# A change to a kernel

A Trainium2 kernel in raw Bass. Each change is traced through the code before it is run; then its result is given, and at the end why.

## The inputs

From the reference program:

~~~python
D_MODEL = 1024
BATCH = 1
SEQ = 512
DEPTH = 2
DEC_BATCH = 1
DEC_SEQ = 32
PAST_LEN = 512
CHUNK = 64
EPS = 1e-6
N_AB = (DEPTH + 1) // 2
N_C = DEPTH // 2
H_A = D_MODEL // 256
DK_A = 128
DV_A = 128
CONV_W = 4
A_QK = H_A * DK_A
A_V = H_A * DV_A
CONV_DIM = 2 * A_QK + A_V
H_B = D_MODEL // 256
HD_B = 128
B_W = H_B * HD_B
FOX_QBLK = 128
HQ_C = D_MODEL // 64
HKV_C = HQ_C // 4
G_C = HQ_C // HKV_C
HD_C = 64
WINDOW = 128
NB_C = WINDOW // CHUNK
H_X = 4
HD_X = 128
MEM_LEN = 256
D_FF = 4 * D_MODEL
AB_IN = CONV_DIM + A_V + 2 * H_A + 3 * B_W + H_B
AB_MIX = A_V + B_W
C_IN = (HQ_C + 2 * HKV_C) * HD_C
C_MIX = HQ_C * HD_C
kernel_name = 'hybrid_stream_gdn_fox_swa_step'
~~~

The reference program's inputs, by name, type and shape:

~~~text
x_prompt: float32 [1, 512, 1024]
mem_prompt: float32 [1, 256, 1024]
x_sample: float32 [1, 32, 1024]
state_gdn: float32 [1, 1, 4, 128, 128]
state_gdn_conv: float32 [1, 1, 3, 1536]
cache_fox_k: float32 [1, 1, 512, 4, 128]
cache_fox_v: float32 [1, 1, 512, 4, 128]
cache_fox_logf: float32 [1, 1, 512, 4]
cache_swa_k: float32 [1, 1, 128, 4, 64]
cache_swa_v: float32 [1, 1, 128, 4, 64]
cache_mem_k: float32 [2, 1, 256, 4, 128]
cache_mem_v: float32 [2, 1, 256, 4, 128]
g_mix: float32 [2, 1024]
w_in_ab: float32 [1, 1024, 3596]
conv_w_a: float32 [1, 4, 1536]
a_log_a: float32 [1, 4]
dt_bias_a: float32 [1, 4]
onorm_g_a: float32 [1, 128]
f_bias_b: float32 [1, 4]
w_out_ab: float32 [1, 1024, 1024]
w_in_c: float32 [1, 1024, 1536]
sinks_c: float32 [1, 16]
w_out_c: float32 [1, 1024, 1024]
g_mem: float32 [2, 1024]
w_xkv: float32 [2, 1024, 1024]
g_cross: float32 [2, 1024]
w_xq: float32 [2, 1024, 512]
w_xo: float32 [2, 512, 1024]
g_mlp: float32 [2, 1024]
w_up: float32 [2, 1024, 4096]
w_down: float32 [2, 4096, 1024]
g_final: float32 [1024]
~~~

## The kernel

This version passes the check below. Parts that the changes do not touch are left out, as marked.

~~~python
import concourse.bass as bass
from concourse import mybir
from contextlib import ExitStack
def build_program(nc, t):
    f32, f32r = mybir.dt.float32, mybir.dt.float32r
    ALU, ACT, AX = mybir.AluOpType, mybir.ActivationFunctionType, mybir.AxisListType
    D = t["x_prompt"].shape[2]
    NPT = t["x_prompt"].shape[1]
    NS = t["x_sample"].shape[1]
    N = NPT + NS
    HALF = N // 2
    KT = D // 128
# ... lines 13 to 24 left out
    TT = NPT // 128
    NTOK = TT + 1
    EPS = 1e-6
    BIG = 1e30
    TOK = [(j, 128 * j, 128) for j in range(TT)] + [(TT, NPT, NS)]
# ... lines 30 to 57 left out
    with ctx:
        def sem(name):
            return ctx.enter_context(nc.semaphore(name))
        cursor = [(nc.sbuf_base + 31) // 32 * 32]
        def place(name, shape, dt=f32, at=None):
            size = 4
            for n in shape[1:]:
                size *= n
            size = (size + 31) // 32 * 32
            if at is None:
                at = cursor[0]
                cursor[0] += size
            return nc.alloc_sbuf_tensor_at(name, shape, dt, offset=at)
# ... lines 71 to 73 left out
        xl_at = cursor[0]
        xl = place("xl", [128, KT, N], f32r)
        stage_at = cursor[0]
        stage = [place(f"stage{s}", [128, 2048]) for s in range(2)]
        wh = [place(f"wh{s}", [128, 2048], f32r) for s in range(2)]
        wl = [place(f"wl{s}", [128, 2048], f32r) for s in range(2)]
        rstd = place("rstd", [128, N])
# ... lines 81 to 86 left out
        ident = place("ident", [128, 128])
# ... lines 88 to 102 left out
        NROW = 9 * KT + CW * NCONV + 1
# ... lines 104 to 106 left out
        eps_col = place("eps_col", [128, 1])
# ... lines 108 to 115 left out
        token_rstd = place("token_rstd", [128, NTOK])
# ... lines 117 to 130 left out
        x_rows, par_rows, conv_rows = arena(("x_rows", [128, NTOK, D]), ("par_rows", [NROW, 128]),
# ... lines 132 to 195 left out
        S = delta_buf("S", [128, 4, H, 128])
# ... lines 197 to 224 left out
        assert 16 * QW <= 4128 and 2 * 4128 <= 16 * N
        PTQ = [place("PTQ0", [128, 2, 512], at=ARENA + 4 * (8 + HKV) * N), place("PTQ1", [128, 2, 512], at=upper_at)]
        assert 2 * 512 <= 2 * N and upper_at + 4 * 2 * 512 <= constants_end
        bias_q = place("bias_q", [128, HQ, 256], at=delta_at + 4 * H * N + 4 * 2 * D)
        assert HQ * 256 <= 2 * KT * MEM
        bias_s = place("bias_s", [128, HKV, WIN + NS], at=constants_end)
        assert HKV * (WIN + NS) <= len(LEVELS) * 128
        (kvT, kv_n, q_x, kxT, PTX, stack_x) = arena(
            ("kvT", [128, KT, MEM]), ("kv_n", [128, 2, D]), ("q_x", [128, H, N]),
            ("kxT", [128, H, MEM]), ("PTX", [128, 2, 5 * 128]), ("stack_x", [128, HD]))
        hh, hl, rel, hsq, dtmp = arena(
            ("hh", [128, KT, N], f32r), ("hl", [128, KT, N], f32r), ("rel", [128, 2, N]),
# ... lines 237 to 242 stand in the diff
        def column(row):
            return cols[:, row:row + 1]
        NORM_ROW = [0, 2, 4, 1, 3, 5, 6, 7, 8]
# ... lines 246 to 249 left out
        ONORM = 9 * KT + CW * NCONV
        w_loaded = [sem(f"w_loaded{s}") for s in range(2)]
        w_hi = sem("w_hi")
# ... lines 253 to 259 stand in the diff
        stat_done, rstd_ready = sem("stat_done"), sem("rstd_ready")
        act_step, dve_step = sem("act_step"), sem("dve_step")
        stored = sem("stored")
        relu_ready, hh_ready, hsq_ready, h_ready = (sem("relu_ready"), sem("hh_ready"), sem("hsq_ready"),
# ... lines 264 to 299 left out
        first_loaded, first_hi, first_lo, late_loaded = (sem("first_loaded"), sem("first_hi"), sem("first_lo"),
# ... lines 301 to 318 left out
        def fox_units():
            out = []
            for h in range(H):
                hd = slice(h * HD, (h + 1) * HD)
                for j, a, P in TOK[:TT]:
                    o = (slice(None), H + h, slice(a, a + P))
                    out.append(unit(kind="fox", P=P, q=[qb_f[:, h, a:a + P]], keys=[[(kb_f[:, h, 0:a + P], a + P)]],
                                    bias=nF[:, h, :], PT=PT0,
# ... lines 327 to 329 left out
            out.insert(2, unit(kind="fox", P=H * NS, stack=H, q=[qb_f[:, h, NPT:N] for h in range(H)],
                               keys=[[(kpT[:, h, :], PAST), (kb_f[:, h, NPT:N], NS)] for h in range(H)],
                               bias=nF_s[:, :], PT=PT0,
# ... lines 333 to 335 left out
        def cross_units():
            out = []
            for h in range(0, H, 2):
                for j, a, P in TOK[:TT]:
# ... lines 340 to 342 left out
                    out.append(unit(kind="cross", h=h, P=P, q=[q_x[:, g, a:a + P] for g in (h, h + 1)],
                                    keys=[[(kvT[:, g, :], MEM)] for g in (h, h + 1)], scale=1.0,
                                    PT=PTX, v=vv, D=HD, hi=xh[o], lo=xl[o]))
# ... lines 346 to 463 left out
            p = chunks_of(j)
            return list(zip(p, p[::-1]))
        MEM_PARTS = {4: (0, 1), 5: (2, 3, 4), 6: (5, 6, 7)}
# ... lines 467 to 472 stand in the diff
            if name in ("in_a", "in_b", "in_c", "mem0", "mem1", "xq0", "xq1", "out0", "out1"):
                w, c0 = {"in_a": (t["w_in_ab"][0], 0), "in_b": (t["w_in_ab"][0], 16 * 128 + 2 * H),
                         "in_c": (t["w_in_c"][0], 0), "mem": (t["w_xkv"][l], 0), "xq": (t["w_xq"][l], 0),
                         "out": (t["w_out_ab"][0] if l == 0 else t["w_out_c"][0], 0)}[
                             name if name in ("in_a", "in_b", "in_c") else name[:-1]]
                v = w.rearrange("(k p) n -> p k n", p=128)
                return lambda i: v[:, :, bass.ds(c0 + 256 * i, 256)]
            v = t["w_xo"][l].rearrange("(k p) n -> p k n", p=128)
            return lambda i: v[:, :, bass.ds(512 * i, 512)]
# ... lines 482 to 489 stand in the diff
                sp.dma_start(stage[slot][:, :].rearrange("p (k n) -> p k n", k=kt), source
                             ).then_inc(w_loaded[slot], 16)
            def first_pair(name, kt=KT):
# ... lines 493 to 495 left out
            def rest(name, kt=KT):
                p0, _, panels, _ = LIN[name]
                src = loads_of(name)
                if panels > 2:
                    with sp.Fori(1, panels // 2) as i:
# ... lines 501 to 529 left out
            sp.wait_ge(x_turned, KT)
            w = t["w_in_ab"][0].rearrange("(k p) n -> p k n", p=128)
            sp.dma_start(w_gate[:, :, 0:2 * H], w[:, :, 16 * 128:16 * 128 + 2 * H]).then_inc(gate_in, 16)
            sp.dma_start(w_gate[:, :, 2 * H:3 * H], w[:, :, w.shape[2] - H:w.shape[2]]).then_inc(gate_in, 16)
# ... lines 534 to 540 left out
            for dst, src_, signal in ((kp_rows, "cache_fox_k", kpast_in), (vp_n, "cache_fox_v", vpast_in)):
                if dst is kp_rows:
                    sp.wait_ge(w_lo, PIECES * LIN["out0"][0])
                else:
                    sp.wait_ge(product_done, LIN["out0"][1])
                sp.dma_start(dst[:, :, :], t[src_][0, 0].rearrange("(c p) h d -> p c (h d)", p=128)
                             ).then_inc(signal, 16)
            for j, a, P in TOK:
                sp.wait_ge(turn_act, NTOK + j + 1)
                dst = t["o_p_fox_v"][0, 0, a:a + P] if j < TT else t["o_s_fox_v"][0, 0]
                sp.dma_start(dst.rearrange("p h d -> p (h d)"), vb_n[0:P, j, :]).then_inc(v_stored, 16)
            sp.wait_ge(ol_ready, sum(GROUP["fox"]))
            first_pair("out0")
            sp.wait_ge(rec_dve, 2 * len(CHUNKS))
            sp.dma_start(t["o_p_gdn_state"][0, 0].rearrange("h k v -> k h v"), S[:, 0, :, :]).then_inc(state_stored, 16)
            sp.dma_start(t["o_s_gdn_state"][0, 0].rearrange("h k v -> k h v"), S[:, 3, :, :]).then_inc(state_stored, 16)
            sp.wait_ge(arena_free, 1)
            sp.wait_ge(state_stored, 32)
# ... lines 559 to 562 left out
            sp.wait_ge(drained, DRAINED["in_c"] + 4)
            sp.dma_start(kc_rows[:, :], t["cache_swa_k"][0, 0].rearrange("p h d -> p (h d)")).then_inc(swa_loaded, 16)
            sp.dma_start(vc_rows[:, :], t["cache_swa_v"][0, 0].rearrange("p h d -> p (h d)")).then_inc(swa_loaded, 16)
            memory_loads(1)
            for j in (TT - 1, TT):
                P, to = TOK[j][2], "p" if j < TT else "s"
                sp.wait_ge(rows_copied, 4)
                sp.dma_start(t[f"o_{to}_swa_v"][0, 0].rearrange("p h d -> p (h d)"), v_cn[0:P, j, :]
                             ).then_inc(swa_stored, 16)
                sp.wait_ge(past_copied, 1)
# ... lines 573 to 575 left out
            for j, a, P in TOK:
                sp.wait_ge(y_left, j + 1)
                sp.wait_ge(y_right, j + 1)
                sp.dma_start(t["o_y_prompt"][0, a:a + P, :] if j < TT else t["o_y_sample"][0], y_rows[0:P, j, :]
                             ).then_inc(y_stored, 16)
            sp.wait_ge(stored, 16 * STORES_TOTAL)
            sp.wait_ge(swa_stored, 16 * 4)
            sp.wait_ge(v_stored, 16 * NTOK)
            sp.wait_ge(y_stored, 16 * NTOK)
        @block.gpsimd
        def _(pool):
            n = [0]
            def step(inst):
                inst.then_inc(mask_done, 1)
                n[0] += 1
                pool.wait_ge(mask_done, n[0])
            def low_parts(s, need):
                pool.wait_ge(w_hi, need)
                for i in range(PIECES):
                    part = slice(i * 2048 // PIECES, (i + 1) * 2048 // PIECES)
                    pool.tensor_tensor(wl[s][:, part], stage[s][:, part], wh[s][:, part].bitcast(f32), ALU.subtract
                                       ).then_inc(w_lo, 1)
            def select(m, pattern, base, mult, op, fill):
                step(pool.affine_select(out=m, in_=m, pattern=pattern, base=base, channel_multiplier=mult,
                                        compare_op=op, fill=fill))
            for m, v in ((ident, 0.0), (ones, 1.0), (eps_col, EPS)):
# ... lines 602 to 613 stand in the diff
                step(pool.memset(m[:, :], v))
            step(pool.memset(level[:, :, :], 0.0))
            step(pool.memset(gates_raw[:, :, :], 0.0))
            step(pool.memset(chunk_rows[:, :, :], 0.0))
# ... lines 618 to 620 left out
            select(upper[:, :], [[1, NPT]], 0, -1, ALU.is_ge, 0.0)
# ... lines 622 to 632 left out
            for n_, s in enumerate(LEVELS):
                part = level[:, n_, :].rearrange("p (b r c) -> p b r c", r=2, c=s)[:, :, 1, :]
                step(pool.memset(part, 1.0))
            for n_, s in enumerate(LEVELS):
                part = level[:, n_, :].rearrange("p (b r c) -> p b r c", r=2, c=s)[:, :, 1, :]
# ... lines 638 to 642 left out
            for n_, s in enumerate(LEVELS):
                part = level[:, n_, :].rearrange("p (b r c) -> p b r c", r=2, c=s)[:, :, 1, :]
# ... lines 645 to 664 left out
            for what in DELTA:
                if what == ("inv", "uw", 0):
# ... lines 667 to 669 left out
                    for i in range(PIECES // 2, PIECES):
                        part = slice(i * 2048 // PIECES, (i + 1) * 2048 // PIECES)
                        pool.tensor_tensor(wl[0][:, part], stage[0][:, part], wh[0][:, part].bitcast(f32),
                                           ALU.subtract).then_inc(fox_lo, 1)
                    pool.wait_ge(fox_lo, PIECES // 2)
# ... lines 675 to 678 left out
            pool.wait_ge(w_hi, LIN["out0"][0] + 1)
            for i in range(PIECES // 2):
                part = slice(i * 2048 // PIECES, (i + 1) * 2048 // PIECES)
                pool.tensor_tensor(wl[0][:, part], stage[0][:, part], wh[0][:, part].bitcast(f32), ALU.subtract
                                   ).then_inc(w_lo, 2)
# ... lines 684 to 689 left out
        def _(pe):
            TOKENS = ((0, HALF), (HALF, N))
# ... lines 692 to 699 left out
            def pair(free, Pn, tpp, kt, halves, X, ready, after_first=None, order=None, between=None, halved=False):
# ... lines 701 to 704 left out
                for s in range(2):
                    if s and between is not None:
                        between()
                    def low_ready(ks):
                        if not (s == 0 and halved):
                            pe.wait_ge(w_lo, PIECES * (Pn + s) + max(ks) * PIECES // kt + 1)
# ... lines 711 to 734 left out
            def one_pair(name, i, X, ready=None, kt=KT, halves=TOKENS, after_first=None, order=None,
                         between=None, halved=False):
                p0, _, _, tpp = LIN[name]
                d0 = DRAINED[name] + 2 * tpp * i
                pair(lambda n_: (drained, d0 + n_ - 1) if not isinstance(d0, int) or d0 + n_ >= 2 else None,
                     p0 + 2 * i, tpp, kt, halves, X, ready, after_first, order, between, halved)
            def rest(name, X, kt=KT, halves=TOKENS):
                panels = LIN[name][2]
                if panels > 2:
                    for i in range(1, panels // 2):
                        one_pair(name, i, X, None, kt, halves)
            def product(name, X, ready, kt=KT, halves=TOKENS, after_first=None):
                one_pair(name, 0, X, ready, kt, halves, after_first)
# ... lines 748 to 754 stand in the diff
                        mm = pe.matmul(MP[:, half, 0:HALF], ones[:, :], acc[:, a:b], start=True, stop=True)
                    mm.then_inc(stat_done, 1)
                return go
            def rows_of(buf, first=0):
                return [buf[:, k, :] for k in range(first, KT)]
            XS = (rows_of(xh), rows_of(xl))
            CROSS_XS = (rows_of(xh, H), rows_of(xl, H))
            OUT0_XS = tuple([y_split[:, H * part + h, 0:N] for h in range(H)] + rows_of(buf, H)
                            for part, buf in enumerate((xh, xl)))
            def keep_busy(count, bank):
                for _ in range(count):
                    pe.matmul(bank[:, 0:128], ident[:, :], ident[:, :], start=True, stop=True, skip_group_check=True)
            def attention(name, also=lambda i: None):
# ... lines 768 to 802 left out
                def values(u):
# ... lines 804 to 820 left out
                    for g in range(1 if shared else G_):
                        w = (G_ if shared else 1) * P
                        for c, (n, v) in enumerate(U["v"]):
                            at = (c * G_ + g) * P
                            mm = pe.matmul(MP[0:U["D"], 2 + u % 2, g * P:g * P + w], v[g],
                                           U["PT"][0:n, u % 2, at:at + w], start=(c == 0), stop=(c == last),
                                           skip_group_check=True)
# ... lines 828 to 834 left out
                for i in range(-1, count + lag + 1):
# ... lines 836 to 843 left out
                    if i == 0:
                        if name == "fox":
                            pe.wait_ge(turn_act, 2 * NTOK + 1)
                        keep_busy({"fox": 8}.get(name, 3), MP[:, 2, :])
                    also(i)
            pe.wait_ge(mask_done, FIRST_MASKS)
            keep_busy(24, LP[:, 3, :])
# ... lines 851 to 857 stand in the diff
            mm.then_inc(param_turned, 1)
            def turn_x(k):
                if k >= 3:
                    pe.wait_ge(x_done, k - 2)
                for j, a, P in TOK[:TT]:
                    mm = pe.transpose(MP[:, k % 3, a:a + P], x_rows[0:P, j, 128 * k:128 * k + 128], ident[:, :])
# ... lines 864 to 882 stand in the diff
            for k in range(KT):
                for n_, (w, X) in enumerate(((wgh, xh), (wgh, xl), (wgl, xh))):
                    for half, (a, b) in enumerate(TOKENS):
                        mm = pe.matmul(MP[0:GATES, half, 0:HALF], w[:, k, :], X[:, k, a:b],
                                       start=(k == 0 and n_ == 0), stop=(k == KT - 1 and n_ == 2))
            mm.then_inc(gate_pe, 1)
            rest("in_a", XS)
            pe.wait_ge(mask_done, MASKS)
            pe.wait_ge(gate_dve, 2)
            for j, a, P in TOK:
                mm = pe.transpose(MP[0:P, 2, GATES * j:GATES * j + GATES], gT[:, a:a + P], ident[0:GATES, 0:GATES])
# ... lines 894 to 900 left out
            def forget_sums():
                pe.wait_ge(gate_dve, GATE_LOGF)
                pe.wait_ge(gate_in, 16 * 3)
                for i, logf in enumerate((gates_raw[:, 0:TT, 2 * H:3 * H], lf_past[:, :, :])):
                    out = MP[:, 0, TT * H * i:TT * H * (i + 1)].rearrange("p (j h) -> p j h", h=H)
                    pe.matmul(out, upper[:, 0:128], logf, start=(i == 0), stop=False, skip_group_check=True)
                    for j in range(TT - 1):
                        pe.matmul(out[:, j + 1:TT, :], ones[:, :],
                                  logf[:, j:j + 1, :].to_broadcast([128, TT - 1 - j, H]), start=False, stop=False,
                                  skip_group_check=True)
# ... lines 911 to 913 left out
                pe.matmul(out, upper[0:NS, 0:NS], gates_raw[0:NS, TT, 2 * H:3 * H], start=False, stop=True,
                          skip_group_check=True).then_inc(forget_pe, 1)
# ... lines 916 to 918 left out
            pe.transpose(MP[0:2 * NCONV * PAD, 3, 0:128], conv_new[:, :, :, :].rearrange("p a i f -> p (a i f)"),
                         ident[:, :]).then_inc(conv_turned, 1)
# ... lines 921 to 942 left out
            pe.wait_ge(turn_act, 2 * NTOK)
            def forget_rows_sample():
# ... lines 945 to 949 left out
                for h in range(H):
                    own = forget[0:NS, 2 * TT * H + h:2 * TT * H + h + 1].to_broadcast([NS, NS])
                    mm = pe.matmul(LP[NS * h:NS * h + NS, 3, 0:NS], own, ident[0:NS, 0:NS], start=True, stop=True,
                                   skip_group_check=True)
                mm.then_inc(rows_pe, 1)
            def delta_sums(i):
# ... lines 956 to 958 left out
                if i == 0:
                    pe.wait_ge(rows_act, H + 1)
                    pe.wait_ge(turn_act, 2 * NTOK + PAST // 128)
# ... lines 962 to 1341 left out
            for j, a, P in TOK:
                if j == 0:
                    keep_busy(8, MP[:, 2, :])
                    pe.wait_ge(y_scaled, KT)
                if j >= 2:
                    pe.wait_ge(y_left, j - 1)
                    pe.wait_ge(y_right, j - 1)
                for k in range(KT):
                    mm = pe.transpose(LP[0:P, 2 * (j % 2) + k // 4, 128 * (k % 4):128 * (k % 4) + 128],
# ... lines 1351 to 1357 stand in the diff
                                       skip_group_check=True)
                    mm.then_inc(stat_done, 1)
        @block.scalar
        def _(act):
# ... lines 1362 to 1370 left out
            def split(s, need):
                act.wait_ge(w_loaded[s], need)
                act.copy(wh[s][:, :], stage[s][:, :]).then_inc(w_hi, 1)
# ... lines 1374 to 1382 left out
            def product(name):
                p0, t0, panels, tpp = LIN[name]
                with act.Fori(0, panels // 2) as i:
                    splits(p0, t0, tpp, i)
# ... lines 1387 to 1393 stand in the diff
                act.activation(xh[:, k, :], x[:, k, :], ACT.Copy, scale=gain(n_, k)).then_inc(xh_ready, 1)
            def make_rstd(n_, squared=False):
                act.wait_ge(stat_done, n_ + 1)
                src = MP[:, 0:2, 0:HALF]
                dst = rstd[:, :].rearrange("p (a n) -> p a n", a=2)
                step(act.activation(dst, src, ACT.Ln, bias=eps_col[:, :], scale=1.0 / D))
                settled()
                if squared:
                    act.activation(rstd[:, :], rstd[:, :], ACT.Exp, scale=-1.0).then_inc(rstd_ready, 1)
                else:
                    act.activation(rstd[:, :], rstd[:, :], ACT.Exp, scale=-0.5).then_inc(rstd_ready, 1)
            def attention(name, also=lambda i: None):
                u0, count = GROUP[name]
                def exps(u):
# ... lines 1408 to 1410 left out
                    for g in range(U["G"]):
                        at = slice(g * nk, (g + 1) * nk)
                        cross = U["kind"] == "cross"
                        inst = act.activation(probs_of(u, at), LP[0:P, 2 * s, at] if cross else probs_of(u, at),
                                              ACT.Exp, bias=nm[0:P, u % 3, g:g + 1], scale=1.0 if cross else -1.0,
                                              accum_out=rs[0:P, u % 3, g:g + 1])
# ... lines 1417 to 1430 left out
                def high(u):
                    U = UNITS[u]
                    act.wait_ge(o_ready, u + 1)
                    act.copy(U["hi"], out_bank(U, u)).then_inc(oh_ready, 1)
# ... lines 1435 to 1453 left out
            for name in ("g_mix", "g_cross", "g_mlp", "g_final", "g_mem"):
# ... lines 1455 to 1458 left out
                act.dma_start(par_rows[row:row + rows_, :], src).then_inc(par_loaded, 16)
                row += rows_
            act.dma_start(par_rows[row:row + CW * NCONV, :],
                          t["conv_w_a"][0].rearrange("i (f p) -> (i f) p", p=128)).then_inc(par_loaded, 16)
            row += CW * NCONV
            act.dma_start(par_rows[row:row + 1, :], t["onorm_g_a"]).then_inc(par_loaded, 16)
            act.dma_start(conv_rows[:, :], t["state_gdn_conv"][0, 0].rearrange("i (f p) -> (i f) p", p=128)
                          ).then_inc(par_loaded, 16)
            first = stage[0][:, :].rearrange("p (k n) -> p k n", k=KT)
            act.dma_start(first[:, 0:4, :], loads_of("in_a")(0)[:, 0:4, :]).then_inc(first_loaded, 16)
            act.dma_start(first[:, 4:8, :], loads_of("in_a")(0)[:, 4:8, :]).then_inc(w_loaded[0], 16)
# ... lines 1470 to 1489 stand in the diff
            def conv_row(f):
                act.wait_ge(conv_dve, CW * (f + 1))
                if f % H < FLIPPED:
                    act.activation(ua[:, f, 0:NPT], conv_sum[:, f % 2, 0:NPT], ACT.Silu)
                else:
                    by_half = [v.rearrange("p (j c n) -> p j c n", j=TT, c=2)
                               for v in (ua[:, f, 0:NPT], conv_sum[:, f % 2, 0:NPT])]
                    for c in range(2):
                        act.activation(by_half[0][:, :, 1 - c, :], by_half[1][:, :, c, :], ACT.Silu)
                act.activation(ua[:, f, NPT:N], conv_sum[:, f % 2, NPT + PAD:NPT + PAD + NS], ACT.Silu
                               ).then_inc(conv_act, 1)
            for T in range(NCONV + H):
                if T % 2:
                    split_after("in_a", T)
# ... lines 1504 to 1510 left out
            act.copy(gates_raw[:, 0:TT, :].rearrange("p j c -> p (j c)"), MP[:, 2, 0:GATES * TT]).then_inc(gate_act, 1)
            act.copy(gates_raw[0:NS, TT, :], MP[0:NS, 2, GATES * TT:GATES * NTOK]).then_inc(gate_act, 1)
            def gate_chain():
                act.wait_ge(gate_dve, 4)
                act.activation(gates_all[:, :, :], gates_all[:, :, :], ACT.Exp).then_inc(gate_act, 1)
                act.activation(gate_par[:, 0, :], gate_par[:, 0, :], ACT.Exp).then_inc(gate_act, 1)
                act.wait_ge(gate_act, 5)
                act.activation(gates_all[:, :, :], gates_all[:, :, :], ACT.Ln, bias=one_col[:, :]).then_inc(gate_act, 1)
# ... lines 1519 to 1525 left out
            for T in range(NCONV):
# ... lines 1527 to 1536 left out
                if T == 6:
                    for h in range(H):
                        act.wait_ge(rows_pe, h + 1)
                        act.copy(nF[:, h, 0:NPT], MP[:, h, :]).then_inc(rows_act, 1)
                if T == 7:
                    for j, a, P in TOK:
                        row = k_out[j][:, :] if j < TT else k_out_s[:, :]
                        act.wait_ge(turn_pe, j + 1)
                        act.copy(row, MP[0:P, j % 4, :]).then_inc(turn_act, 1)
# ... lines 1546 to 1550 left out
                if T == 9:
                    for j, a, P in TOK:
                        act.wait_ge(turn_pe, NTOK + j + 1)
                        act.copy(vb_n[0:P, j, :], MP[0:P, (NTOK + j) % 4, :]).then_inc(turn_act, 1)
                if T == 4:
                    act.wait_ge(conv_turned, 1)
                    act.copy(conv_newT[:, :], MP[0:2 * NCONV * PAD, 3, 0:128]).then_inc(conv_out, 1)
# ... lines 1558 to 1562 left out
            for c in range(PAST // 128):
                act.wait_ge(turn_pe, 2 * NTOK + c + 1)
                act.copy(kpT[:, :, 128 * c:128 * c + 128],
                         MP[:, (2 * NTOK + c) % 4, :].rearrange("p (h n) -> p h n", h=H)).then_inc(turn_act, 1)
            def delta_rstds(i):
                if i == 0:
                    act.wait_ge(rows_pe, H + 1)
                    act.copy(nF_s[:, 0:PAST], LP[:, 2, :])
                    act.copy(nF_s[:, PAST:N], LP[:, 3, 0:NS]).then_inc(rows_act, 1)
                f = (i - 3) // 2
                if i % 2 and 0 <= f < 2 * H:
# ... lines 1574 to 1578 left out
                    act.activation(rstd[:, :].rearrange("p (a n) -> p a n", a=2), LP[:, 2:4, 0:HALF], ACT.Ln,
                                   bias=eps_col[:, :]).then_inc(head_ln, 1)
# ... lines 1581 to 1610 left out
            def turn_in(kind, j):
# ... lines 1612 to 1616 left out
                if kind == "v":
                    for h in range(H):
                        inst = act.activation(vbt[j][0:P, h, :], MP[0:P, 0, 128 * h:128 * h + 128], ACT.Copy,
                                              scale=gates[0:P, j, h:h + 1])
# ... lines 1621 to 1662 left out
            def norm(name, j, h):
                _, a, P = TOK[j]
                n_ = OUTS.index(j)
                if name == "sq":
# ... lines 1667 to 1671 left out
                    inst = act.activation(unread[0:P, h, :], o_rows[j][0:P, h, :], ACT.Square,
                                          accum_out=head_ss[0:P, h:h + 1])
# ... lines 1674 to 1699 left out
            def layer_end(l):
                act.wait_ge(stored, 16 * STORES[0])
                for T in range(KT):
# ... lines 1703 to 1705 left out
                    if T == 1:
                        act.wait_ge(mem_loaded, 16 * (l + 1))
                        for c in range(MEM // 128):
                            step(act.activation(m_squares[:, :], m_rows[:, c, :], ACT.Square,
                                                accum_out=mem_ss[:, c:c + 1]))
# ... lines 1711 to 1800 left out
            def window_attention():
                def exps(u):
# ... lines 1803 to 1809 left out
                    for g in range(4 if j < TT else 1):
                        inst = act.activation(pq[u % 3][:, g, 0:w], sA[:, s, g, 0:w], ACT.Exp,
                                              bias=nm_q[:, s, g:g + 1], scale=-1.0, accum_out=rs_q[:, s, g:g + 1])
                    inst.then_inc(quad_exp, 1)
                def pt(u):
# ... lines 1815 to 1819 left out
                    act.copy(PTQ[u % 2][:, 0, 0:w], MP[:, 0, 0:w]).then_inc(first_copied, 1)
# ... lines 1821 to 1825 left out
                def wide(u):
# ... lines 1827 to 1830 left out
                    act.copy(y_q[:, u % 2, 0:2 * P], MP[:, 2 + u % 2, 256:256 + 2 * P]).then_inc(quad_wide, 1)
                count = len(QUADS)
                for i in range(count + 3):
# ... lines 1834 to 1839 left out
                    if i == 0:
                        act.wait_ge(rows_turned, 1)
                        act.copy(v_cn[:, 0:2, :].rearrange("p c n -> p (c n)"), MP[:, 1, :]).then_inc(rows_copied, 1)
                        act.copy(v_cn[:, 2:4, :].rearrange("p c n -> p (c n)"), MP[:, 2, :]).then_inc(rows_copied, 1)
                        act.copy(v_cn[0:NS, TT, :], MP[0:NS, 3, 0:256]).then_inc(rows_copied, 1)
                        act.copy(kc_out[0:NS, TT % 2, :], MP[0:NS, 3, 256:512]).then_inc(rows_copied, 1)
# ... lines 1846 to 1852 left out
            act.wait_ge(stat_done, 7)
            for P, part in ((128, slice(0, TT)), (NS, slice(TT, NTOK))):
                step(act.activation(token_rstd[0:P, part], MP[0:P, 0, part], ACT.Ln, bias=eps_col[0:P, :],
                                    scale=1.0 / D))
# ... lines 1857 to 1859 left out
            inst.then_inc(rstd_ready, 1)
            act.wait_ge(rstd_ready, 7)
            for j, a, P in TOK:
                act.wait_ge(y_turned, j + 1)
                act.activation(y_rows[0:P, j, 0:512], LP[0:P, 2 * (j % 2), :], ACT.Copy,
                               scale=token_rstd[0:P, j:j + 1]).then_inc(y_left, 1)
            assert STORES[0] == STORES_TOTAL, STORES[0]
        @block.vector
        def _(dve):
# ... lines 1869 to 1872 left out
                return n[0]
            def after(count):
                dve.wait_ge(dve_step, count)
# ... lines 1876 to 1884 stand in the diff
            def low_part(n_, i, k):
                dve.wait_ge(xh_ready, KT * n_ + i + 1)
                dve.scalar_tensor_tensor(out=xl[:, k, :], in0=x[:, k, :], scalar=gain(n_, k),
                                         in1=xh[:, k, :].bitcast(f32), op0=ALU.mult, op1=ALU.subtract
                                         ).then_inc(xs_ready, 1)
            def banks(T):
                s = T % 2
                return LP[:, 2 * s:2 * s + 2, 0:HALF]
            def two(v):
                return v.rearrange("p (a n) -> p a n", a=2)
            def residual_tile(name, k):
                t0 = LIN[name][1]
                dve.wait_ge(product_done, t0 + k + 1)
                dve.tensor_tensor(two(x[:, k, :]), banks(k), two(x[:, k, :]), ALU.add).then_inc(x_done, 1)
                dve.wait_ge(x_done, NORM_BASE[RES[name]] + k + 1)
                dve.nop().then_inc(drained, 1)
            def attention(name, also=lambda i: None):
# ... lines 1902 to 1943 left out
                def low(u):
                    U = UNITS[u]
                    dve.wait_ge(oh_ready, u + 1)
                    dve.tensor_tensor(U["lo"], out_bank(U, u), U["hi"].bitcast(f32), ALU.subtract
                                      ).then_inc(ol_ready, 1)
                lag = 2 + extra_lag(name)
                for i in range(count + lag + 2):
                    turns = ([scored(u0 + i)] if i < count else []) + (
                        [normed(u0 + i - lag + 1)] if lag - 1 <= i < count + lag - 1 else [])
                    while turns:
                        turns = [g for g in turns if next(g, "end") != "end"]
                    if i > lag + 1:
                        low(u0 + i - lag - 2)
# ... lines 1957 to 1962 stand in the diff
            dve.wait_ge(param_ready, 1)
            for k in range(KT + 1):
                if k < KT:
                    if k % 2 == 0:
                        dve.wait_ge(x_turned, k + 1)
                        if k:
                            dve.wait_ge(x_done, k)
                        dve.tensor_copy(x[:, k, 0:NPT], MP[:, k % 3, :]).then_inc(x_done, 1)
# ... lines 1971 to 1977 stand in the diff
                            ).then_inc(param_ready, 1)
            dve.wait_ge(gate_act, 1)
            dve.tensor_tensor(wgl[:, :, :], w_gate[:, :, :], wgh[:, :, :].bitcast(f32), ALU.subtract
                              ).then_inc(gate_dve, 1)
            dve.wait_ge(rstd_ready, 1)
            ta = LIN["in_a"][1]
            def conv_rows_sum(f):
# ... lines 1985 to 1988 left out
                for i in range(1, CW):
                    dve.wait_ge(conv_dve, CW * f + i)
                    dve.scalar_tensor_tensor(out=out, in0=ua[:, f, i:i + width], scalar=conv_w(i, f), in1=out,
                                             op0=ALU.mult, op1=ALU.add).then_inc(conv_dve, 1)
            for T in range(NCONV + H):
# ... lines 1994 to 2001 left out
                else:
                    dve.tensor_tensor(two(z[:, T - NCONV, :]), banks(T), two(rstd[:, :]), ALU.mult).then_inc(drained, 1)
# ... lines 2004 to 2040 left out
            def attention_masks():
                dve.wait_ge(mask_done, MASKS)
# ... lines 2043 to 2391 left out
    for name, shape in outs:
# ... lines 2393 to 2396 left out
~~~

## The check

Each version is built for the chip and then run in the instruction-level simulator with its race detector on. The run must end, and the outputs must be finite and agree with the reference within bounds. A version can fail by a data race, a semaphore race, a deadlock, NaN or inf, wrong values, a read of memory that it has not written, or a refusal by the build. The simulator fills memory that was never written with NaN and refuses most reads of bytes that still belong to an earlier tile.

## Change 1, to the kernel above

~~~diff
--- before.py
+++ after.py
@@ -237,6 +237,9 @@
             ("hsq", [128, 2, N]), ("dtmp", [128, 2, N]))
         y_rows, = arena(("y_rows", [128, NTOK, D]))
         yT = place("yT", [128, KT, N], at=xh_at)
+        act_squares, dve_squares = [place(f"x_squares{i}", [128, D], at=xl_at + 4 * N * (KT - 2 * i))
+                                    for i in (2, 1)]
+        assert D <= 2 * N
         assert peak[0] <= nc.sbuf_usable_end, (peak[0], nc.sbuf_usable_end)
         LP = ctx.enter_context(nc.psum_tensor("LP", [128, 4, 512], f32))
         MP = ctx.enter_context(nc.psum_tensor("MP", [128, 4, 512], f32))
@@ -253,7 +256,10 @@
         w_lo = sem("w_lo")
         product_done = sem("product_done")
         drained = sem("drained")
-        x_loaded, par_loaded, mask_done = sem("x_loaded"), sem("par_loaded"), sem("mask_done")
+        x_loaded = [sem(f"x_loaded{j}") for j in range(NTOK)]
+        par_loaded, mask_done = sem("par_loaded"), sem("mask_done")
+        ss_act, ss_dve, ss_ln, ss_exp, ss_turned = (sem("ss_act"), sem("ss_dve"), sem("ss_ln"), sem("ss_exp"),
+                                                    sem("ss_turned"))
         param_turned, param_ready = sem("param_turned"), sem("param_ready")
         x_turned, x_done = sem("x_turned"), sem("x_done")
         sq_ready, sq_used, xh_ready, xs_ready = sem("sq_ready"), sem("sq_used"), sem("xh_ready"), sem("xs_ready")
@@ -467,6 +473,7 @@
         STORES = [0]
         PIECES = 4
         block = ctx.enter_context(nc.Block())
+        ACT_SQUARES, DVE_SQUARES = (2, TT), (0, 1, 3)
         IN_B = (2, 3, 4, 5, 0, 1)
         def loads_of(name):
             l = int(name[-1]) if name[-1].isdigit() else 0
@@ -482,8 +489,8 @@
         @block.sync
         def _(sp):
             for j, a, P in TOK[:TT]:
-                sp.dma_start(x_rows[:, j, :], t["x_prompt"][0, a:a + P, :]).then_inc(x_loaded, 16)
-            sp.dma_start(x_rows[0:NS, TT, :], t["x_sample"][0]).then_inc(x_loaded, 16)
+                sp.dma_start(x_rows[:, j, :], t["x_prompt"][0, a:a + P, :]).then_inc(x_loaded[j], 16)
+            sp.dma_start(x_rows[0:NS, TT, :], t["x_sample"][0]).then_inc(x_loaded[TT], 16)
             def load(slot, source, kt, panel):
                 if not (isinstance(panel, int) and panel < 2):
                     sp.wait_ge(w_lo, PIECES * (panel - 1))
@@ -602,12 +609,16 @@
                 step(pool.memset(m[:, :], v))
             select(ident[:, :], [[-1, 128]], 0, 1, ALU.not_equal, 1.0)
             assert n[0] == FIRST_MASKS, n[0]
-            pool.wait_ge(first_hi, 1)
-            pool.tensor_tensor(wl[0][:, 0:1024], stage[0][:, 0:1024], wh[0][:, 0:1024].bitcast(f32), ALU.subtract
-                               ).then_inc(first_lo, 1)
-            pool.wait_ge(w_hi, 1)
-            pool.tensor_tensor(wl[0][:, 1024:2048], stage[0][:, 1024:2048], wh[0][:, 1024:2048].bitcast(f32),
-                               ALU.subtract).then_inc(w_lo, PIECES)
+            for k in range(KT):
+                part = slice(256 * k, 256 * k + 256)
+                if k < 4:
+                    pool.wait_ge(first_hi, 1 + k // 2)
+                else:
+                    pool.wait_ge(w_hi, 1)
+                inst = pool.tensor_tensor(wl[0][:, part], stage[0][:, part], wh[0][:, part].bitcast(f32), ALU.subtract)
+                inst.then_inc(first_lo, 1)
+            pool.wait_ge(first_lo, KT)
+            pool.nop().then_inc(w_lo, PIECES)
             low_parts(1, 2)
             for m, v in ((upper, 1.0), (chunk_upper, 1.0), (chunk_later, 1.0),
                          (chunk_mask, 0.0), (diag_mask, 0.0), (dist_p, 0.0), (dist_s, 0.0)):
@@ -748,7 +759,7 @@
                 rest(name, X, kt, halves)
             def stat(n):
                 def go():
-                    pe.wait_ge(sq_used, KT * (n + 1))
+                    pe.wait_ge(sq_used, KT * n)
                     if n:
                         pe.wait_ge(rstd_ready, n)
                     for half, (a, b) in enumerate(TOKENS):
@@ -851,7 +862,8 @@
             pe.wait_ge(par_loaded, 16 * 8)
             pe.transpose(MP[:, 3, 256:256 + NROW], par_rows[:, :], ident[0:NROW, 0:NROW])
             pe.transpose(MP[:, 3, 384:384 + PAD * NCONV], conv_rows[:, :], ident[0:PAD * NCONV, 0:PAD * NCONV])
-            pe.wait_ge(x_loaded, 16 * NTOK)
+            for j in range(NTOK):
+                pe.wait_ge(x_loaded[j], 16)
             for k in range(KT):
                 mm = pe.transpose(MP[:, 3, NS * k:NS * k + NS], x_rows[0:NS, TT, 128 * k:128 * k + 128],
                                   ident[0:NS, 0:NS])
@@ -864,19 +876,25 @@
                 mm.then_inc(x_turned, 1)
             for k in range(3):
                 turn_x(k)
-            def first_stat():
-                pe.wait_ge(x_done, KT)
-                pe.wait_ge(param_ready, 2)
-                stat(0)()
+            def spread_rstd():
+                pe.wait_ge(ss_exp, 2)
+                for j, at, P in TOK:
+                    mm = pe.matmul(LP[:, 2 + j // TT, at % NPT:at % NPT + P],
+                                   token_rstd[0:P, j:j + 1].to_broadcast([P, 128]), ident[0:P, 0:P],
+                                   start=True, stop=True, skip_group_check=True)
+                mm.then_inc(stat_done, 1)
             def first_reads(i):
                 if i + 3 < KT:
                     turn_x(i + 3)
-                if i < 5:
-                    keep_busy(3 if i else 7, LP[:, 3, :])
+                if i == 0:
+                    keep_busy(7, LP[:, 3, :])
+                if i == 3:
+                    spread_rstd()
+                if i == 5:
+                    pe.wait_ge(rstd_ready, 1)
                 pe.wait_ge(xs_ready, i + 1)
-                if i % 4 == 0:
-                    pe.wait_ge(*((first_lo, 1) if i == 0 else (w_lo, PIECES)))
-            one_pair("in_a", 0, XS, first_reads, after_first=first_stat, halved=True)
+                pe.wait_ge(first_lo, i + 1)
+            one_pair("in_a", 0, XS, first_reads, halved=True)
             pe.wait_ge(gate_act, 1)
             pe.wait_ge(gate_dve, 1)
             pe.wait_ge(rstd_ready, 1)
@@ -1351,7 +1369,7 @@
                                       yT[:, k, a:a + P], ident[:, :])
                 mm.then_inc(y_turned, 1)
                 if j == 0:
-                    pe.wait_ge(sq_used, KT * 7)
+                    pe.wait_ge(sq_used, KT * 6)
                     pe.wait_ge(rstd_ready, 6)
                     for i, at, Q in TOK:
                         mm = pe.matmul(MP[0:Q, 0, i:i + 1], acc[:, at:at + Q], ones[:, 0:1], start=True, stop=True,
@@ -1387,7 +1405,7 @@
             def square(n_, k):
                 act.wait_ge(x_done, NORM_BASE[n_] + k + 1)
                 if k >= 2:
-                    act.wait_ge(sq_used, KT * n_ + k - 1)
+                    act.wait_ge(sq_used, KT * (n_ - 1) + k - 1)
                 act.activation(sq[:, k % 2, :], x[:, k, :], ACT.Square).then_inc(sq_ready, 1)
             def high_part(n_, k):
                 act.wait_ge(x_done, NORM_BASE[n_] + k + 1)
@@ -1470,20 +1488,41 @@
             for i, name in enumerate(("a_log_a", "dt_bias_a", "f_bias_b")):
                 act.dma_start(gate_par[:, i, :], t[name][0].partition_broadcast(128)).then_inc(late_loaded, 16)
             act.dma_start(sinks[:, :], t["sinks_c"][0].partition_broadcast(128)).then_inc(late_loaded, 16)
+            act.wait_ge(ss_dve, 1)
+            for i, j in enumerate(ACT_SQUARES):
+                P = TOK[j][2]
+                act.wait_ge(x_loaded[j], 16)
+                if i:
+                    act.wait_ge(ss_act, i)
+                inst = act.activation(act_squares[0:P, :], x_rows[0:P, j, :], ACT.Square, accum_out=token_rstd[0:P, j:j + 1])
+                inst.then_inc(ss_act, 1)
             act.wait_ge(first_loaded, 16)
-            act.copy(wh[0][:, 0:1024], stage[0][:, 0:1024]).then_inc(first_hi, 1)
+            act.copy(wh[0][:, 0:512], stage[0][:, 0:512]).then_inc(first_hi, 1)
             act.wait_ge(param_ready, 1)
-            for k in range(KT):
+            high_part(0, 0)
+            act.copy(wh[0][:, 512:1024], stage[0][:, 512:1024]).then_inc(first_hi, 1)
+            for k in range(1, KT):
                 if k % 2:
                     act.wait_ge(x_turned, k + 1)
                     act.copy(x[:, k, 0:NPT], MP[:, k % 3, :]).then_inc(x_done, 1)
-                square(0, k)
                 high_part(0, k)
                 if k == 1:
                     act.wait_ge(w_loaded[0], 16)
                     act.copy(wh[0][:, 1024:2048], stage[0][:, 1024:2048]).then_inc(w_hi, 1)
+                    act.wait_ge(ss_dve, 1 + len(DVE_SQUARES))
+                    act.wait_ge(ss_act, len(ACT_SQUARES))
+                    for P, part in ((128, slice(0, TT)), (NS, slice(TT, NTOK))):
+                        act.activation(token_rstd[0:P, part], token_rstd[0:P, part], ACT.Ln, bias=eps_col[0:P, :],
+                                       scale=1.0 / D).then_inc(ss_ln, 1)
+                    act.wait_ge(ss_ln, 2)
+                    for P, part in ((128, slice(0, TT)), (NS, slice(TT, NTOK))):
+                        act.activation(token_rstd[0:P, part], token_rstd[0:P, part], ACT.Exp, scale=-0.5
+                                       ).then_inc(ss_exp, 1)
+                if k == 4:
+                    act.wait_ge(stat_done, 1)
+                    act.copy(rstd[:, 0:NPT], LP[:, 2, 0:NPT])
+                    act.copy(rstd[:, NPT:N], LP[:, 3, 0:NS]).then_inc(rstd_ready, 1)
             split(1, 16)
-            make_rstd(0)
             act.wait_ge(gate_in, 16 * 3)
             act.copy(wgh[:, :, :], w_gate[:, :, :]).then_inc(gate_act, 1)
             act.preload_act_table_set("silu_and_others")
@@ -1876,9 +1915,9 @@
             def settled():
                 after(n[0])
             def accumulate(n_, k):
-                dve.wait_ge(sq_ready, KT * n_ + k + 1)
+                dve.wait_ge(sq_ready, KT * (n_ - 1) + k + 1)
                 if k:
-                    dve.wait_ge(sq_used, KT * n_ + k)
+                    dve.wait_ge(sq_used, KT * (n_ - 1) + k)
                     dve.tensor_tensor(acc[:, :], acc[:, :], sq[:, k % 2, :], ALU.add).then_inc(sq_used, 1)
                 else:
                     dve.tensor_copy(acc[:, :], sq[:, 0, :]).then_inc(sq_used, 1)
@@ -1957,6 +1996,14 @@
                     also(i)
             step(dve.memset(one_col[:, :], 1.0))
             step(dve.memset(big_col[:, :], 3e38))
+            dve.memset(token_rstd[:, :], 1.0).then_inc(ss_dve, 1)
+            dve.wait_ge(ss_dve, 1)
+            for i, j in enumerate(DVE_SQUARES):
+                P = TOK[j][2]
+                dve.wait_ge(x_loaded[j], 16)
+                dve.wait_ge(ss_dve, 1 + i)
+                dve.tensor_tensor_reduce(dve_squares[0:P, :], x_rows[0:P, j, :], x_rows[0:P, j, :], 1.0, 0.0,
+                                         ALU.mult, ALU.add, token_rstd[0:P, j:j + 1]).then_inc(ss_dve, 1)
             dve.wait_ge(param_turned, 1)
             dve.tensor_copy(cols[:, :], MP[:, 3, 256:256 + NROW]).then_inc(param_ready, 1)
             dve.tensor_copy(x[:, :, NPT:N], MP[:, 3, 0:NS * KT].rearrange("p (k n) -> p k n", k=KT))
@@ -1971,7 +2018,6 @@
                 if k:
                     dve.wait_ge(x_done, k)
                     low_part(0, k - 1, k - 1)
-                    accumulate(0, k - 1)
             step(dve.memset(ua[:, :, 0:PAD], 0.0))
             dve.tensor_copy(ua[:, :, PAD + NPT:PAD + NPT + PAD].rearrange("p f i -> p i f"),
                             MP[:, 3, 384:384 + PAD * NCONV].rearrange("p (i f) -> p i f", i=PAD)
~~~

### Trace

1. The hunks in order:
- Buffers: `act_squares` and `dve_squares` are laid over xl.
- Semaphores: `x_loaded` becomes one per token tile, and five `ss_*` semaphores are added.
- SP: each x_rows load increments its own semaphore.
- Pool: the first panel's low parts go in eight slices counted on `first_lo`, then a `nop` adds PIECES to `w_lo`.
- `stat`, `square`, `accumulate` and the final stat: sq counts drop by one norm (KT = 8).
- PE: `first_stat` is replaced by `spread_rstd` into LP banks 2 and 3; `first_reads` gets new waits.
- ACT: squares, Ln/Exp on token_rstd, and copies from LP to rstd; `make_rstd(0)` goes.
- DVE: a memset of token_rstd and three `tensor_tensor_reduce`; `accumulate(0, ...)` goes.

2. Placement. N = 544, KT = 8, D = 1024, so 2N = 1088 >= D. `act_squares` starts at xl row 4 (rows 4 and 5), `dve_squares` at row 6 (rows 6 and 7, ending inside xl). No space is added. Can the scratch collide with `low_part`, which writes xl? `low_part(0, 4)` waits `xh_ready` 5. ACT issues that high part after `act.wait_ge(ss_act, len(ACT_SQUARES))` and `act.wait_ge(ss_dve, 1 + len(DVE_SQUARES))`, both in the k == 1 block. Every scratch write has therefore completed before rows 4 to 7 are rewritten. Rows 0 to 3 are not scratch. PE reads row k only after `xs_ready` k+1. Closed.

3. Squares. DVE memsets token_rstd to 1.0 (`ss_dve` 1), and ACT waits for that before its first accum. ACT takes j = 2 and 4 and DVE takes 0, 1 and 3: all five columns, no overlap. Each read waits on its own `x_loaded[j]` at 16, one DMA per semaphore. ACT's second square waits `ss_act` 1 before reusing the scratch; DVE waits 1, 2, 3 before its three. Both read SBUF fp32 at partition 0, legal for their engines. The other `accum_out` uses in the kernel likewise take the written sum directly.

4. Ln and Exp. Does Ln read `eps_col` before Pool writes it? ACT at k = 1 has waited `x_turned` 2, which PE increments after `pe.wait_ge(mask_done, FIRST_MASKS)`, and the eps memset is in that count. Ln reads [0:128, 0:4] and [0:32, 4], all written. Exp waits `ss_ln` 2 and PE waits `ss_exp` 2. The result is exp(-0.5 ln(ss/D + eps)), the former formula.

5. `spread_rstd`. For j = 0..3 the output is LP bank 2 at 0, 128, 256, 384, width 128; for j = 4, 512 % 512 = 0 in bank 3, width 32. The sum over p of rstd[p]·ident[p, n] is rstd[n] in all 128 rows. A start clears bits and not data, per the Trainium skill's PSUM page, so the four bank-2 groups do not spoil each other. ACT copies bank 2 to rstd[0:512] and bank 3 to rstd[512:544], which fills N. The increment is on the second copy; ACT's queue is strict FIFO (the PSUM page), and rstd's consumers wait `rstd_ready`.

6. Do these banks hold partial sums of the first product? `banks(T)` gives tile 0 LP 0:2 and tile 1 LP 2:4. The body of `pair` is partly left out. The removed lines ran `keep_busy` with start into LP bank 3 for i < 5 inside `first_reads`, so tile 1 cannot have been accumulating there by i = 4. The spread is at i = 3. At i == 5 PE waits `rstd_ready` 1, that is, until ACT has read both banks. Between the spread and that wait PE writes only MP bank 1 through `turn_x(7)` and tile 0's LP 0:2. No same-bank access with ACT remains.

7. Is there a cycle? ACT at k = 4 waits `stat_done` 1 from PE at i = 3. PE before that needs:
- `x_done` 1, 2, 3, 4 in `turn_x(3..6)`; the fourth comes from ACT's k = 3 copy, which needs `x_turned` 4 from PE i = 0.
- `xs_ready` 3, from ACT `high_part(0, 2)` and DVE.
- `first_lo` 3, from Pool after `first_hi` 2; ACT issues that copy before its loop.
- `ss_exp` 2, from ACT k = 1.

All precede ACT's wait. `high_part(0, 4)`, before the wait, needs `x_done` 5: DVE copies k = 4 after `x_turned` 5, from PE i = 1. PE at i = 5 then needs `rstd_ready`, which ACT gives at k = 4 without more from PE. At the start, `high_part(0, 0)` needs `x_done` 1, from DVE after `turn_x(0)`, which waits on nothing of that loop. DVE's squares need only x loads. No cycle.

8. First panel. Slices of 256 columns match `p (k n)` with n = 256. `first_hi` 1 covers k = 0, 1; `first_hi` 2 covers k = 2, 3; `w_hi` 1 covers k = 4..7. `first_loaded` fills k = 0..3 and `w_loaded[0]` the rest. PE's wait `first_lo` i+1 covers both wh and wl of row i. Does the `nop` signal early? The PSUM page warns that a sequencer increment is no completion signal, but `pool.wait_ge(first_lo, KT)` before it waits for all eight completions. `w_lo` still gains 4.

9. Removed waits. `first_stat` waited `x_done` 8 and `param_ready` 2 before writing MP. PE's next printed MP write is the gate product, after `gate_act` 1 and `gate_dve` 1. ACT and DVE issue those after their MP reads on in-order queues; `xs_ready` 8 also covers the x tiles.

x_rows reuse: `x_turned` KT is given by `turn_x(7)` at i = 4, after the spread saw `ss_exp`. All square reads are done by then.

The removed `square(0, k)` waited `x_done` k+1; `high_part(0, k)` keeps the same wait, and `high_part(0, 0)` still precedes ACT's k = 1 copy, so x_done's two incrementers stay ordered.

10. Counts. Norm 1 now starts sq at 0: `accumulate(1, k)` waits `sq_ready` k+1, `stat(1)` waits `sq_used` 8, and the final stat waits 48 = six norms of 8. `stat_done` still reaches 1 from the spread, so `make_rstd(n_)`'s n_+1 and the final 7 hold. `square(1, k >= 2)` waits k-1. Consistent.

11. Forecast. No fault is found. The riskiest access is the spread into LP banks 2 and 3 during the first product, closed by `pe.wait_ge(rstd_ready, 1)` at i == 5. What remains is the unprinted body of `pair` and the builder's acceptance of `tensor_tensor_reduce`. A pass is expected.

Verdict before the run: it passes the check (chance of passing: 79 in 100).

### Result

The version passed the check. It also gave the right result on a Trainium2 chip.

## Why change 1 passed

A near version failed with a data race:

~~~text
RaceCondition: Single-core race (core 0)
WRITE(x_squares1_216) without proper synchronization with prior op WRITE(x_squares1_216) which is DVE instruction #4, but this WRITE is only synchronized with DVE instructions through #3.
Prior Instruction I-16452 : DVE TENSOR_TENSOR_REDUCE wait:S[x_loaded0]>=16 out=[dt.float32@x_squares1_216_set:[[1024, 128], [1, 1024]], dt.float32@token_rstd_88_set:[[5, 128], [1, 1]]] in=[dt.float32@x_rows_89_set:[[5120, 128], [1, 1024]], dt.float32@x_rows_89_set:[[5120, 128], [1, 1024]], 0, 1] isa_opcode=174 verify=True op_name=TENSOR_TENSOR_REDUCE rd1_en=True subdim=0 shape=CustomDveShape.TTSS imm2=0.0 row=1 perf_max=0 stateful=False 
[cut]
~~~

From that version to this one:

~~~diff
--- before.py
+++ after.py
@@ -1490,7 +1490,9 @@
             act.dma_start(sinks[:, :], t["sinks_c"][0].partition_broadcast(128)).then_inc(late_loaded, 16)
             act.wait_ge(ss_dve, 1)
-            for j in ACT_SQUARES:
+            for i, j in enumerate(ACT_SQUARES):
                 P = TOK[j][2]
                 act.wait_ge(x_loaded[j], 16)
+                if i:
+                    act.wait_ge(ss_act, i)
                 inst = act.activation(act_squares[0:P, :], x_rows[0:P, j, :], ACT.Square, accum_out=token_rstd[0:P, j:j + 1])
                 inst.then_inc(ss_act, 1)
@@ -1997,7 +1999,8 @@
             dve.memset(token_rstd[:, :], 1.0).then_inc(ss_dve, 1)
             dve.wait_ge(ss_dve, 1)
-            for j in DVE_SQUARES:
+            for i, j in enumerate(DVE_SQUARES):
                 P = TOK[j][2]
                 dve.wait_ge(x_loaded[j], 16)
+                dve.wait_ge(ss_dve, 1 + i)
                 dve.tensor_tensor_reduce(dve_squares[0:P, :], x_rows[0:P, j, :], x_rows[0:P, j, :], 1.0, 0.0,
                                          ALU.mult, ALU.add, token_rstd[0:P, j:j + 1]).then_inc(ss_dve, 1)
~~~

All three DVE squares write the same scratch, `dve_squares` (the tensor `x_squares1`), and both ACT squares write `act_squares`. The scratch contents are never used, only the sums in `token_rstd`, so reuse looks harmless. It is still a write after a write.

The near version's DVE loop waited only on `x_loaded[j]`. Its message names a WRITE of `x_squares1_216` not synchronized with the prior WRITE by DVE instruction #4: three memsets come first, so #4 is the first `TENSOR_TENSOR_REDUCE`, waiting on `x_loaded0`. The deciding rule comes from the message: the detector does not take issue order on DVE as ordering two writes. The Trainium skill's VectorE page says the DRAIN does not make a same-engine read-after-write safe; it does not state this write-after-write case.

Here `dve.wait_ge(ss_dve, 1 + i)` gives waits at 1, 2 and 3, so each reduce starts after the memset or the previous reduce completed. ACT has the same shape and gets `act.wait_ge(ss_act, i)`; that pair is not in the printed message, so a report there is likely, not shown.

Handing the scratch back to xl is safe too. ACT waits for `ss_dve` 4 and `ss_act` 2 in its k == 1 block, before the `high_part(0, 4)` that `low_part(0, 4)` needs.

The trace in hindsight. Step 3 decided it: it found the `ss_act` 1 wait and the `ss_dve` waits 2 and 3 that separate writes to each scratch, the lines the near version lacked. Step 2 closed the handover to xl.

Step 6 rested on the left-out body of `pair`: which banks the first product holds was inferred from the removed `keep_busy`, which shows only bank 3. Step 9's reuse of `x_rows` rested on arena lines not printed.

The result settles that the build accepts `tensor_tensor_reduce` and that the simulator reports no conflict over the spread in LP banks 2 and 3. The chip run also gave the right result.

To carry over. When a change makes a loop on DVE or ACT write the same throwaway scratch each trip, check that each trip waits for the previous one's completion, even if nobody reads the scratch. Then check that the buffer's next owner waits for the last trip.
